# A change to a kernel

A Trainium2 kernel in raw Bass. Each change is traced through the code before it is run; then its result is given, and at the end why.

## The inputs

From the reference program:

~~~python
D_MODEL = 1024
BATCH = 1
SEQ = 1024
DEPTH = 1
DEC_BATCH = 8
DEC_SEQ = 4
PAST_LEN = 1024
PAGE_SIZE = 128
N_HEADS = 8
HEAD_DIM = 64
KV_HEADS = 4
ATT_WIDTH = N_HEADS * HEAD_DIM
IDX_HEADS = 8
IDX_DIM = 64
TOPK_MAX = 256
Q_BLOCK = 128
HG_HEADS = 4
HG_KDIM = 128
HG_VDIM = 128
HG_KWIDTH = HG_HEADS * HG_KDIM
HG_VWIDTH = HG_HEADS * HG_VDIM
HG_CHUNK = 64
D_FF = 2816
ROPE_THETA = 10000.0
NORM_EPS = 1e-6
_SEGMENTS = (ATT_WIDTH, KV_HEADS * HEAD_DIM, KV_HEADS * HEAD_DIM,
             IDX_HEADS * IDX_DIM, IDX_DIM, IDX_HEADS,
             HG_KWIDTH, HG_KWIDTH, HG_VWIDTH, HG_VWIDTH,
             D_MODEL, D_MODEL)
IN_COLS = sum(_SEGMENTS)
kernel_name = 'hybrid_dsa_hgrn2_macaron_step'
F32 = jnp.float32
~~~

The reference program's inputs, by name, type and shape:

~~~text
x_prompt: float32 [1, 1024, 1024]
x_sample: float32 [8, 4, 1024]
cache_k: float32 [1, 80, 128, 4, 64]
cache_v: float32 [1, 80, 128, 4, 64]
cache_idx_k: float32 [1, 80, 128, 64]
state_hgrn: float32 [1, 8, 4, 128, 128]
page_table: int32 [8, 8]
hg_lower_bound: float32 [2, 512]
ffn1_norm: float32 [1, 1024]
ffn1_w_gate: float32 [1, 1024, 2816]
ffn1_w_up: float32 [1, 1024, 2816]
ffn1_w_down: float32 [1, 2816, 1024]
mix_norm: float32 [1, 1024]
w_in: float32 [1, 1024, 5704]
q_norm: float32 [1, 64]
k_norm: float32 [1, 64]
hg_norm: float32 [1, 128]
w_branch_attn: float32 [1, 512, 1024]
w_branch_hgrn: float32 [1, 512, 1024]
w_out: float32 [1, 1024, 1024]
ffn2_norm: float32 [1, 1024]
ffn2_w_gate: float32 [1, 1024, 2816]
ffn2_w_up: float32 [1, 1024, 2816]
ffn2_w_down: float32 [1, 2816, 1024]
~~~

## The kernel

This version passes the check below. Parts that the changes do not touch are left out, as marked.

~~~python
import math
from contextlib import ExitStack
import numpy as np
import concourse.bass as bass
from concourse import mybir
from concourse.bass import DynSlice
F32 = mybir.dt.float32
F32R = mybir.dt.float32r
I32 = mybir.dt.int32
ACT = mybir.ActivationFunctionType
ALU = mybir.AluOpType
AX = mybir.AxisListType
P = 128
D = 1024
KD = D // P
SEQ = 1024
TILES = SEQ // P
TT = TILES + 1
DB, DT = 8, 4
NS = DB * DT
T = SEQ + NS
CH = 352
# ... lines 23 to 35 left out
        self.blocks = ExitStack()
# ... lines 37 to 41 left out
        for sem in self.cleared:
# ... lines 43 to 46 left out
    def sb(self, name, shape, dt=F32, side=None, align=32):
        return self.stack.enter_context(self.nc.sbuf_tensor(f"{self.tag}_{name}", shape, dt, side=side, align_bytes=align))
    def ps(self, name, shape, dt=F32):
        return self.stack.enter_context(self.nc.psum_tensor(f"{self.tag}_{name}", shape, dt))
    def sem(self, name):
        self.sems.append(self.nc.alloc_semaphore(name=f"{self.tag}_{name}"))
        return self.sems[-1]
# ... lines 54 to 56 left out
        for sem in Scope.retired:
# ... lines 58 to 63 left out
def idle_products(nc, out, ident, count):
    for _ in range(count):
        nc.tensor.matmul(out, ident[:, :], ident[:, :], start=True, stop=True)
# ... lines 67 to 70 left out
def feed_forward(nc, tag, xT, hhi, hlo, gain, w_gate, w_up, w_down, ident, ones, x_in=None, gain_row=None, next_gain=None,
                 y_out=None, constants=None, x_out=None):
# ... lines 73 to 133 left out
        def bank(i, j):
            return j % 3 if next_gain is not None and isinstance(i, int) and i == LAST else j % 4
# ... lines 136 to 139 left out
            def load(i, u, wait=True):
                if wait:
                    sp.wait_ge(w_lo_done, 6 * i + u - RAW + 1)
                if u < 4:
                    src = (wg, wu)[u % 2][:, :, DynSlice((2 * i + u // 2) * P, P)]
                    dst = raw[:, u % RAW, :].rearrange("p (k f) -> p k f", k=KD)
                else:
                    src = wd[DynSlice(2 * i + u - 4, 1)].rearrange("a p n -> (a p) n")
                    dst = raw[:, u % RAW, :]
                sp.dma_start(dst, src).then_inc(raw_loaded[u % RAW], 16)
# ... lines 150 to 264 left out
            def inverse_root(e):
                w = size(e % NCH)
                act.wait_ge(var_ready, e - E0 + 1)
                if e > E0:
                    act.wait_ge(scaled, 2 * (e - E0))
                nc.scalar.activation(root[:, 0:w], var[:, 0:w], ACT.Ln).then_inc(logged, 1)
                act.wait_ge(logged, e - E0 + 1)
                nc.scalar.activation(root[:, 0:w], root[:, 0:w], ACT.Exp, scale=-0.5).then_inc(rooted, 1)
# ... lines 273 to 725 left out
HD = 64
HEADS, KV = 8, 4
# ... lines 728 to 767 left out
        turned = s.ps("turned", [P, 2, 4, P])
# ... lines 769 to 797 left out
            def load(c):
                if c >= 2:
                    sp.wait_ge(w_lo_done, c - 1)
                w, at = width(c), CHUNKS[c][1]
                sp.dma_start(raw[:, c % 2, :, 0:w], wv[:, :, at:at + w]).then_inc(w_loaded[c % 2], 16)
# ... lines 803 to 861 left out
            def turn(m):
                if m < 0 or m >= M or not turns(m):
                    return
                x = count(turns, m)
                if x >= 2:
                    pe.wait_ge(kept_done, x - 1)
                pe.wait_ge(out_done, m + 1)
                for b in range(1 if kind(m) == "ki" else 2):
                    last = nc.tensor.transpose(turned[:, x % 2, b, :], out[:, m % 4, b * P:(b + 1) * P], ident[:, :])
                last.then_inc(turn_done, 1)
# ... lines 872 to 995 left out
SLABS = TILES - 2 + 1
# ... lines 997 to 1000 left out
SW = PAST + DT
# ... lines 1002 to 1028 left out
        part = relus[:, 2, :]
        big = s.ps("big", [P, 6 * 512])
        turned = s.ps("turned", [P, 2, 512])
        q_in = s.sem("q_in")
# ... lines 1033 to 1038 left out
        zeroed, spread_done = s.sem("zeroed"), s.sem("spread_done")
# ... lines 1040 to 1042 left out
        head_scored, relu_done, head_added, masked = (s.sem("head_scored"), s.sem("relu_done"), s.sem("head_added"),
                                                      s.sem("masked"))
# ... lines 1045 to 1253 left out
        def sections(engine, body, peel_last=False):
# ... lines 1255 to 1382 left out
def attention(nc, mixed_d, masks, pages, first_pages_in, table, qT_d, kT_d, v_prompt, v_sample, cache_k, cache_v, causal, own,
# ... lines 1384 to 1386 left out
    with Scope(nc, "att") as s:
# ... lines 1388 to 1411 left out
        bias = s.sb("bias", [P, 2])
        mass = s.sb("mass", [P, 2, HEADS])
        share = s.sb("share", [P, HEADS])
        heads = s.sb("heads", [P, HEADS * HD])
        big = s.ps("big", [P, 6 * 512])
        turned = s.ps("turned", [P, 2, 512])
# ... lines 1418 to 1420 left out
        zeroed, spread_done = s.sem("zeroed"), s.sem("spread_done")
# ... lines 1422 to 1426 left out
        scored, masked, top_done, bias_done, exp_done = (s.sem("scored"), s.sem("masked"), s.sem("top_done"),
                                                         s.sem("bias_done"), s.sem("exp_done"))
# ... lines 1429 to 1433 left out
        new_stored = s.sem("new_stored")
        q_in = s.sem("q_in")
# ... lines 1436 to 1438 left out
        SCALE = HD ** -0.5
# ... lines 1440 to 1484 left out
            def load_q(t):
                if t:
                    sp.wait_ge(lo_done, t + 2)
                for half in range(2):
                    sp.dma_start(q_raw[half * HD:(half + 1) * HD, :, :],
                                 qT_d[:, :, t * P:(t + 1) * P].rearrange("b (e p) t -> p (b e) t", e=2)).then_inc(q_in, 16)
            def store(t):
                sp.wait_ge(out_kept, t + 1)
                sp.dma_start(mixed_d[0:4, :, t * P:(t + 1) * P].rearrange("b p t -> p b t"), tile_out[:, t % 2, :, :]
                             ).then_inc(stored[t % 2], 16)
# ... lines 1495 to 1652 left out
        def _(act):
# ... lines 1654 to 1670 left out
            for a in range(len(steps) + 5):
                if a < len(steps):
# ... lines 1673 to 1681 left out
                    nc.scalar.activation(probs[:, a % 3, 0:n], logits[:, a % 2, 0:n], ACT.Exp, bias=bias[:, a % 2:a % 2 + 1],
                                         scale=SCALE, accum_out=mass[:, t % 2, h:h + 1]).then_inc(exp_done, 1)
# ... lines 1684 to 1704 left out
        def _(dve):
# ... lines 1706 to 1740 left out
            for a in range(len(steps) + 5):
                if a >= 11 and (a - 3) % HEADS == 0:
# ... lines 1743 to 1750 left out
                    half = HEADS * HD // 2
# ... lines 1752 to 1770 left out
                if 2 <= a <= len(steps) + 1:
# ... lines 1772 to 1776 left out
                    nc.vector.tensor_copy(probsT[:, a % 2, 0:n, :],
                                          turned[:, 0, 0:n * P].rearrange("p (a b) -> p a b", b=P)).then_inc(low_ready, 1)
HG = 4
LEVELS = [64, 32, 16, 8, 4, 2, 1]
NL = len(LEVELS) + 1
LATE = NL - 2
# ... lines 1783 to 1788 stand in the diff
        eG = s.sb("eG", [P, T])
        q_in = s.sb("q_in", [P, T])
        kd = s.sb("kd", [P, T])
        kk = s.sb("kk", [P, T])
        tiny = s.sb("tiny", [P, 1])
        logf = s.sb("logf", [P, T])
# ... lines 1795 to 1805 stand in the diff
        new_st = s.sb("new_st", [P, DB, P])
        oT = s.sb("oT", [P, T])
        rec = s.sb("rec", [P, T])
        sq = s.sb("sq", [P, UW])
        var = s.sb("var", [P, UW])
# ... lines 1811 to 1817 stand in the diff
        omlb = s.sb("omlb", [P, HG])
        lmax = s.sb("lmax", [P, HG])
# ... lines 1820 to 1829 stand in the diff
            return [s.sem(f"{name}{u}") for u in range(2)]
        f_loaded, k_loaded, q_loaded, hv_loaded, gate_loaded = (two("f_loaded"), two("k_loaded"), two("q_loaded"),
                                                                two("hv_loaded"), two("gate_loaded"))
        st_loaded, bound_in, reset_in, masks_in, gain_in, own_in = (s.sem("st_loaded"), s.sem("bound_in"), s.sem("reset_in"),
                                                                     s.sem("masks_in"), s.sem("gain_in"), s.sem("own_in"))
        bound_step, bound_exp, bound_ready = s.sem("bound_step"), s.sem("bound_exp"), s.sem("bound_ready")
        f_ready, log_ready, G_ready, eG_ready = s.sem("f_ready"), s.sem("log_ready"), s.sem("G_ready"), s.sem("eG_ready")
# ... lines 1837 to 1843 stand in the diff
        own_ready, new_done, new_scaled, new_ready, new_stored = (s.sem("own_ready"), s.sem("new_done"), s.sem("new_scaled"),
                                                                  s.sem("new_ready"), s.sem("new_stored"))
        S_stored, rec_stored = s.sem("S_stored"), two("rec_stored")
        squared, summed, var_ready, logged, rooted, multiplied, factor_ready, root_ready, normed, rec_ready = (
            s.sem("squared"), s.sem("summed"), s.sem("var_ready"), s.sem("logged"), s.sem("rooted"), s.sem("multiplied"),
            s.sem("factor_ready"), s.sem("root_ready"), s.sem("normed"), s.sem("rec_ready"))
        block = s.block()
        UNITS = 2 * HG
        CHUNKS_OF = (range(0, TILES // 2), range(TILES // 2, TT))
        COLS = (slice(0, SEQ // 2), slice(SEQ // 2, T))
        WIDTH = (SEQ // 2, T - SEQ // 2)
        def wait(engine, sem, value):
            if not isinstance(value, int) or value > 0:
                engine.wait_ge(sem, value)
# ... lines 1858 to 1884 stand in the diff
            b = LEVELS[n - 1]
            return x.rearrange("p (n b) -> p n b", b=2 * b)[:, :, late * b:late * b + b]
        def span(n, u):
            lo = COLS[u].start
            return slice(lo, COLS[u].stop if LEVELS[n - 1] <= 2 else lo + SEQ // 2)
        def within(n, u):
            return slice(0, (span(n, u).stop - span(n, u).start) // 2)
        def side_by_side(n, u):
            lo = COLS[u].start // 2
            return slice(lo, lo + within(n, u).stop)
        def blocks(x, n):
            return x.rearrange("p (n b) -> p n b", b=LEVELS[n - 1])
# ... lines 1897 to 1904 stand in the diff
            def feat(b, h, u, dst, sem):
                sp.dma_start(dst[:, COLS[u]], feat_d[DynSlice(b + h, 1)][:, :, COLS[u]].rearrange("a p t -> (a p) t")
                             ).then_inc(sem[u], 16)
# ... lines 1908 to 1917 stand in the diff
                             hv_d[lo * P:lo * P + SEQ // 2, DynSlice(P * h, P)].rearrange("(n p) v -> p n v", p=P)
                             ).then_inc(hv_loaded[u], 16)
                if u == 1:
                    sp.dma_start(hv[0:NS, TILES, :], hv_d[SEQ:T, DynSlice(P * h, P)]).then_inc(hv_loaded[u], 16)
            def load_gate(h, u):
                wait(sp, rec_ready, 2 * h + u - 1)
                feat(4, h, u, gate, gate_loaded)
# ... lines 1925 to 1964 stand in the diff
            sp.wait_ge(S_stored, 16 * HG)
            sp.wait_ge(new_stored, 16 * HG)
        @block.gpsimd
        def _(pool):
# ... lines 1969 to 1979 left out
            def gated(h, u):
                V = 2 * h + u
# ... lines 1982 to 1995 stand in the diff
            refine(HG - 1, 1)
            gated(HG - 1, 1)
        @block.scalar
        def _(act):
# ... lines 2000 to 2003 left out
            def logs(h, u):
                U = 2 * h + u
# ... lines 2006 to 2015 stand in the diff
                wait(act, S_ready, TILES * (h - 1) + TILES // 2 * (u + 1))
                wait(act, q_in_ready, U - 1)
                if u == 1:
                    wait(act, new_scaled, h)
                nc.scalar.activation(eG[:, COLS[u]], G[:, COLS[u]], ACT.Exp).then_inc(eG_ready, 1)
            def decays(h, u, passes):
                U = 2 * h + u
                lo = COLS[u].start
                for n in passes:
                    act.wait_ge(dist_ready, LATE * U + max(n, 1))
                    if n == 0:
                        wait(act, kd_turned, chunks_through(h - 1, u))
                        if u == 1:
                            e = kd[:, SEQ:T]
                            nc.scalar.activation(e, e, ACT.Exp)
                        for c in range(TILES // 2):
                            end = lo + (c + 1) * P
# ... lines 2033 to 2039 stand in the diff
                            e = nc.scalar.activation(decay[:, 0, at:at + HD], G[:, x + HD:x + P], ACT.Exp,
                                                     bias=middle[:, u, c:c + 1])
                    else:
                        k = half(kL[:, n - 1, span(n, u)], n, 0)
# ... lines 2044 to 2046 left out
                    e.then_inc(decay_ready, 1)
            def square(h, u):
                V, w = 2 * h + u, WIDTH[u]
                act.wait_ge(o_kept, chunks_through(h, u))
                wait(act, root_ready, V)
                nc.scalar.activation(sq[:, 0:w], oT[:, COLS[u]], ACT.Square, scale=float(P) ** -0.5).then_inc(squared, 1)
            def inverse_root(h, u):
                V, w = 2 * h + u, WIDTH[u]
                act.wait_ge(var_ready, V + 1)
                wait(act, normed, V)
                nc.scalar.activation(root[:, 0:w], var[:, 0:w], ACT.Ln).then_inc(logged, 1)
                act.wait_ge(logged, V + 1)
                nc.scalar.activation(root[:, 0:w], root[:, 0:w], ACT.Exp, scale=-0.5).then_inc(rooted, 1)
            def keep_kd(h, n):
                w = P if n < TILES else NS
                act.wait_ge(kd_turned, TT * h + n + 1)
                if n >= 2:
                    act.wait_ge(st_done, TILES * h + n - 1)
                else:
                    wait(act, st_done, TILES * h)
                    wait(act, new_done, h)
                nc.scalar.activation(kdT[0:w, n % 2, :], kd_ps[0:w, 0:P], ACT.Copy).then_inc(kdT_ready, 1)
            def keep_o(h, n):
# ... lines 2070 to 2103 stand in the diff
        def _(dve):
            nc.vector.memset(tiny[:, :], 1.0e-37).then_inc(tiny_set, 1)
# ... lines 2106 to 2111 left out
            nc.vector.tensor_tensor(lsum[:, :], lexp[:, 0, :], lexp[:, 1, :], ALU.add).then_inc(bound_step, 1)
# ... lines 2113 to 2119 left out
            def forget(h, u):
                dve.wait_ge(f_loaded[u], 16 * h + 16)
                nc.vector.tensor_scalar(f[:, COLS[u]], f[:, COLS[u]], omlb[:, DynSlice(h, 1)], lb[:, DynSlice(h, 1)],
                                        ALU.mult, ALU.add).then_inc(f_ready, 1)
            def scan(h, u):
                U = 2 * h + u
                dve.wait_ge(log_ready, U + 1)
                wait(dve, eG_ready, U - 1)
                wait(dve, decay_ready, (LATE + 1) * (U - 1))
                dve.wait_ge(reset_in, 16)
                nc.vector.tensor_tensor_scan(G[:, COLS[u]], reset[:, COLS[u]], logf[:, COLS[u]], 0.0, ALU.mult, ALU.add
                                             ).then_inc(G_ready, 1)
                dve.wait_ge(G_ready, U + 1)
            def distances(h, u, passes):
                U = 2 * h + u
                lo = COLS[u].start
                for n in passes:
                    if n == 0:
# ... lines 2138 to 2140 left out
                        dve.wait_ge(kk_ready, U + 1)
                        if u:
                            wait(dve, kd_turned, chunks_through(h - 1, u))
                            ends = G[:, SEQ:T].rearrange("p (n b) -> p n b", b=DT)[:, :, DT - 1:DT]
                            nc.vector.tensor_tensor(kd[:, SEQ:T].rearrange("p (n b) -> p n b", b=DT),
                                                    kk[:, SEQ:T].rearrange("p (n b) -> p n b", b=DT),
                                                    ends.broadcast_to([P, DB, DT]), ALU.add)
                        starts = G[:, lo:lo + SEQ // 2].rearrange("p (c t) -> p c t", t=P)[:, :, HD - 1]
                        last = nc.vector.tensor_scalar(middle[:, u, :], starts, -1.0, None, ALU.mult)
                    else:
                        b = LEVELS[n - 1]
# ... lines 2152 to 2158 stand in the diff
            def carried_queries(h, u):
                U = 2 * h + u
                dve.wait_ge(eG_ready, U + 1)
                dve.wait_ge(q_loaded[u], 16 * h + 16)
                wait(dve, o_done, chunks_through(h - 1, u))
                nc.vector.tensor_tensor(q_in[:, COLS[u]], q[:, COLS[u]], eG[:, COLS[u]], ALU.mult
                                        ).then_inc(q_in_ready, 1)
            def queries(h, u, passes):
# ... lines 2167 to 2214 stand in the diff
                ends = eG[:, SEQ:T].rearrange("p (b j) -> p b j", j=DT)[:, :, DT - 1:DT]
                nc.vector.tensor_tensor(new_st[:, :, :], st[:, :, :], ends.broadcast_to([P, DB, P]), ALU.mult
                                        ).then_inc(new_scaled, 1)
            def new_states(h):
                dve.wait_ge(new_scaled, h + 1)
                dve.wait_ge(new_done, h + 1)
                for x in range(2):
                    st_x = new_st[:, 4 * x:4 * x + 4, :]
                    new = nc.vector.tensor_tensor(st_x, st_x, sum_ps[:, x, :].rearrange("p (a b) -> p a b", b=P), ALU.add)
                new.then_inc(new_ready, 1)
            def variance(h, u):
# ... lines 2226 to 2232 left out
                nc.vector.tensor_scalar(v, total, 1.0 / P, EPS, ALU.mult, ALU.add).then_inc(var_ready, 1)
            def factor(h, u):
                V, w = 2 * h + u, WIDTH[u]
                dve.wait_ge(multiplied, 2 * V + 2)
                nc.vector.tensor_scalar(tmp[:, 0:w], tmp[:, 0:w], -0.5, 1.5, ALU.mult, ALU.add).then_inc(factor_ready, 1)
            def norm(h, u):
                V, w = 2 * h + u, WIDTH[u]
                dve.wait_ge(root_ready, V + 1)
                wait(dve, rec_stored[u], 16 * h)
# ... lines 2242 to 2278 stand in the diff
            norm(HG - 1, 1)
        @block.tensor
        def _(pe):
# ... lines 2282 to 2303 stand in the diff
                    pe.wait_ge(own_ready, h + 1)
                    for x in range(2):
                        last = nc.tensor.matmul(sum_ps[:, x, :], kdT[0:NS, n % 2, :],
                                                own_v[:, 4 * x:4 * x + 4, :].rearrange("p a b -> p (a b)"),
                                                start=True, stop=True)
# ... lines 2309 to 2321 stand in the diff
                        last = nc.tensor.matmul(o[:, DT * b:DT * (b + 1)], st[:, b, :],
                                                q_in[:, SEQ + DT * b:SEQ + DT * (b + 1)], start=False, stop=(b == DB - 1))
                last.then_inc(o_done, 1)
            def sums(h, u):
# ... lines 2326 to 2363 stand in the diff
    wr = w_hgrn.rearrange("(k p) n -> p k n", p=P)
    halves = raw[:, u, :].rearrange("p (m k f) -> p m k f", m=2, k=4)
# ... lines 2366 to 2369 left out
    engine.dma_start(halves[:, 1, :, :], wr[:, :, DynSlice(n * P, P)]).then_inc(w_loaded[u], 16)
def merge(nc, xT, x_in, mixed_d, feat_d, w_attn, w_hgrn, w_out, raw, w_loaded, ident):
    RING = 3
    with Scope(nc, "merge") as s:
# ... lines 2374 to 2381 left out
        both = s.sb("both", [P, 2, CH])
        ps = s.ps("ps", [P, 2, 2, 512])
# ... lines 2384 to 2397 left out
        def pairs(engine, body):
# ... lines 2399 to 2446 left out
        def _(act):
            def hi(u):
# ... lines 2449 to 2579 left out
        ident = s.sb("ident", [P, P])
        ones = s.sb("ones", [P, P])
        table = s.sb("table", [1, DB * PAGES], I32)
        w_loaded, x_in = [s.sem(f"w_loaded{u}") for u in range(2)], s.sem("x_in")
# ... lines 2584 to 2589 left out
                xT = x1.sb("xT", [P, KD, T], align=512)
# ... lines 2591 to 2605 left out
                masks = mix.sb("masks", [P, SLABS, SW], mybir.dt.bfloat16)
# ... lines 2607 to 2613 left out
            xT = rear.sb("xT", [P, KD, T], align=512)
# ... lines 2615 to 2637 left out
    half = HD // 2
# ... lines 2639 to 2652 left out
    levels = np.concatenate([((s_ // (2 * b) == t_ // (2 * b)) & (s_ % (2 * b) < b))[:, row[row % (2 * b) >= b]] for b in LEVELS]
                            + [s_ == t_], 1)
# ... lines 2655 to 2683 left out
~~~

## The check

Each version is built for the chip and then run in the instruction-level simulator with its race detector on. The run must end, and the outputs must be finite and agree with the reference within bounds. A version can fail by a data race, a semaphore race, a deadlock, NaN or inf, wrong values, a read of memory that it has not written, or a refusal by the build. The simulator fills memory that was never written with NaN and refuses most reads of bytes that still belong to an earlier tile. The race detector takes semaphore waits and drains, with what follows from them, as order. Queue order serves between TensorE's matmuls and transposes, except in the row-tile case below; on another engine it does not order a compute instruction's write after an earlier compute instruction's read, whatever the distance. It also counts as data races, when nothing orders them, two engines on one PSUM bank and 32-partition quadrant, reads included; two matmuls from different row tiles of one tiling mode into one bank and quadrant; and two Pool instructions in which different Q7 cores both read or both write the same 16 partitions, the cores being counted from each operand's start partition. A wait on an engine's compute instruction covers its earlier compute instructions. Most reads of SBUF or PSUM bytes last written under another tensor's name are refused, padding included.

## Change 1, to the kernel above

~~~diff
--- before.py
+++ after.py
@@ -1783,6 +1783,8 @@
 UW = SEQ // 2 + NS
 def recurrence(nc, mixed_d, feat_d, hv_d, state_in, state_prompt, state_sample, bound, hg_gain, resets, level_masks, owner,
                ident, ones, xT, x_d, x_in, w_raw, load_first):
+    RING = 4
+    HALF_AT = (0, 4 * HD)
     with Scope(nc, "hg") as s:
         f = s.sb("f", [P, T])
         G = s.sb("G", [P, T])
@@ -1795,11 +1797,12 @@
         decay = s.sb("decay", [P, LATE, UW // 2])
         q = s.sb("q", [P, T])
         qL = s.sb("qL", [P, NL - 1, T // 2])
+        k_in = s.sb("k_in", [P, T])
         kL = s.sb("kL", [P, LATE + 1, T])
         hv = s.sb("hv", [P, TT, P])
         st = s.sb("st", [P, DB, P])
         gate = s.sb("gate", [P, T])
-        attn = s.sb("attn", [P, 3, P])
+        attn = s.sb("attn", [P, 3, HALF_AT[1] + (NL - 5) * HD + P])
         kdT = s.sb("kdT", [P, 2, P])
         S = s.sb("S", [P, 2, P])
         own_v = s.sb("own_v", [NS, DB, P])
@@ -1811,7 +1814,7 @@
         root = s.sb("root", [P, UW])
         middle = s.sb("middle", [P, 2, TILES // 2])
         reset = s.sb("reset", [P, T])
-        masks = s.sb("masks", [P, (NL - 1) * HD + P], I32)
+        masks = s.sb("masks", [P, (NL - 1) * HD + P])
         own = s.sb("own", [NS, DB])
         lb_in = s.sb("lb_in", [P, 2, HG])
         lb = s.sb("lb", [P, HG])
@@ -1820,10 +1823,10 @@
         lexp = s.sb("lexp", [P, 2, HG])
         lsum = s.sb("lsum", [P, HG])
         gain = s.sb("gain", [P, 2])
-        pairs = s.ps("pairs", [P, 3, 512])
+        pairs = s.ps("pairs", [P, RING, 512])
         o_ps = s.ps("o_ps", [P, 512])
-        kd_ps = s.ps("kd_ps", [P, 512])
-        st_ps = s.ps("st_ps", [P, 512])
+        turned = s.ps("turned", [P, 512])
+        kd_ps, st_ps = turned[:, 0:P], turned[:, P:2 * P]
         sum_ps = s.ps("sum_ps", [P, 2, 512])
         tmp = sq
         def two(name):
@@ -1837,7 +1840,7 @@
         k_ready, q_in_ready, gain_ready = s.sem("k_ready"), s.sem("q_in_ready"), s.sem("gain_ready")
         dist_ready, decay_ready, qL_ready = s.sem("dist_ready"), s.sem("decay_ready"), s.sem("qL_ready")
         tiny_set, kk_logged, kk_ready = s.sem("tiny_set"), s.sem("kk_logged"), s.sem("kk_ready")
-        pairs_done, placed = s.sem("pairs_done"), s.sem("placed")
+        pairs_done, masked = s.sem("pairs_done"), s.sem("masked")
         zeroed = s.sem("zeroed")
         kd_turned, kdT_ready, o_done, o_kept = s.sem("kd_turned"), s.sem("kdT_ready"), s.sem("o_done"), s.sem("o_kept")
         st_done, S_ready = s.sem("st_done"), s.sem("S_ready")
@@ -1858,27 +1861,28 @@
         HALVES = 2 * TILES + 1
         def halves_through(h, n):
             return HALVES * h + min(2 * n + 2, HALVES)
-        def placed_through(h, i):
-            h, i = (h, i) if i >= 0 else (h - 1, HALVES + i)
-            return (4 * HALVES - 1) * h + min(4 * i + 4, 4 * HALVES - 1)
-        def bank(h, i):
-            return (HALVES * h + i) % 3
+        def masked_through(h, i):
+            return HALVES * h + i + 1
         def halves_of(n):
             return ((2 * n, 0), (2 * n + 1, 1)) if n < TILES else ((2 * n, 1),)
         def chunks_through(h, u):
             return TT * h + CHUNKS_OF[u][-1] + 1
         def heads(engine, unit):
             def both(h, first=False, last=False):
-                unit(h, 0, (h, 1), None if first else (h - 1, 1))
-                unit(h, 1, None if last else (h + 1, 0), (h, 0))
+                unit(h, 0, (h, 1), None if first else (h - 1, 1), None if last else (h + 1, 0))
+                unit(h, 1, None if last else (h + 1, 0), (h, 0), None if last else (h + 1, 1))
             both(0, first=True)
             with engine.Fori(1, HG - 1) as h:
                 both(h)
             both(HG - 1, last=True)
         def heads_one_by_one(unit):
             for h in range(HG):
-                unit(h, 0, (h, 1), (h - 1, 1) if h else None)
-                unit(h, 1, (h + 1, 0) if h + 1 < HG else None, (h, 0))
+                later = h + 1 < HG
+                unit(h, 0, (h, 1), (h - 1, 1) if h else None, (h + 1, 0) if later else None)
+                unit(h, 1, (h + 1, 0) if later else None, (h, 0), (h + 1, 1) if later else None)
+        def following(h, u, after):
+            ends = [(after[0], CHUNKS_OF[after[1]][0])] if after else [None]
+            return list(zip(CHUNKS_OF[u], [(h, n) for n in CHUNKS_OF[u][1:]] + ends))
         def tile(n):
             return slice(n * P, (n + 1) * P) if n < TILES else slice(SEQ, T)
         def half(x, n, late):
@@ -1897,8 +1901,7 @@
         def products_of(n, x):
             w = P if n < TILES else NS
             levels = range(1, 5) if x == 0 else range(5 if n < TILES else NL - 2, NL)
-            out = [(y, i * w // 2, w // 2) for i, y in enumerate(levels)]
-            return out + [(NL, len(out) * w // 2, w)] * x
+            return [(y, (y - 1) * HD - HALF_AT[x], w // 2) for y in levels] + [(NL, (NL - 1) * HD - HALF_AT[1], w)] * x
         @block.sync
         def _(sp):
             sp.dma_start(lb_in[:, :, :], bound).then_inc(bound_in, 16)
@@ -1908,10 +1911,14 @@
             def load_f(h, u):
                 wait(sp, qL_ready, (NL - 1) * (2 * h + u - 1))
                 feat(8, h, u, f, f_loaded)
-            def load(h, u):
+            def load_k(h, u):
+                wait(sp, kk_logged, 2 * h + u - 1)
+                wait(sp, k_ready, 2 * h + u - 1)
+                feat(12, h, u, k_in, k_loaded)
+            def load_q(h, u):
                 wait(sp, pairs_done, halves_through(h - 1, CHUNKS_OF[u][-1]))
-                feat(12, h, u, kL[:, LATE, :], k_loaded)
                 feat(0, h, u, q, q_loaded)
+            def load_hv(h, u):
                 wait(sp, o_done, chunks_through(h - 1, u))
                 lo = u * TILES // 2
                 sp.dma_start(hv[:, lo:lo + TILES // 2, :],
@@ -1925,40 +1932,49 @@
             def load_state(h):
                 wait(sp, o_done, TT * h)
                 sp.dma_start(st[:, :, :], state_in[DynSlice(h, 1)].rearrange("a k b v -> (a k) b v")).then_inc(st_loaded, 16)
-            def store(h, u, waited=False):
-                if not waited:
-                    sp.wait_ge(rec_ready, 2 * h + u + 1)
+            def store(h, u):
+                sp.wait_ge(rec_ready, 2 * h + u + 1)
                 sp.dma_start(mixed_d[DynSlice(h + 4, 1)][:, :, COLS[u]].rearrange("a p t -> (a p) t"), rec[:, COLS[u]]
                              ).then_inc(rec_stored[u], 16)
+            def store_new(h):
+                sp.wait_ge(new_ready, h + 1)
+                sp.dma_start(state_sample[DynSlice(h, 1)].rearrange("a k b v -> (a k) b v"), new_st[:, :, :]
+                             ).then_inc(new_stored, 16)
             load_f(0, 0)
+            load_k(0, 0)
             sp.dma_start(reset[:, :], resets).then_inc(reset_in, 16)
-            load(0, 0)
+            load_q(0, 0)
             load_f(0, 1)
-            sp.dma_start(masks[:, :], level_masks.bitcast(I32)).then_inc(masks_in, 16)
+            load_hv(0, 0)
+            load_k(0, 1)
+            sp.dma_start(masks[:, :], level_masks).then_inc(masks_in, 16)
             sp.dma_start(gain[:, 0:1], hg_gain).then_inc(gain_in, 16)
             sp.dma_start(own[:, :], owner).then_inc(own_in, 16)
-            load_state(0)
+            load_q(0, 1)
             load_gate(0, 0)
-            sp.dma_start(xT[:, :, :], x_d).then_inc(x_in, 16)
-            def unit(h, u, after, before):
+            def unit(h, u, after, before, beyond):
+                if u == 0 and before:
+                    store_new(h - 1)
+                if u == 0:
+                    load_state(h)
                 if after:
-                    load(*after)
-                if after:
-                    load_gate(*after)
-                if before:
-                    store(*before, waited=after is not None)
-                if not isinstance(h, int) or h + 1 < HG:
-                    load_f(h + 1, u)
+                    load_hv(*after)
+                if u == 0 and not before:
+                    sp.dma_start(xT[:, :, :], x_d).then_inc(x_in, 16)
+                if beyond:
+                    load_f(*beyond)
+                    load_k(*beyond)
+                    load_q(*beyond)
                 if u == 1:
                     sp.wait_ge(S_ready, TILES * h + TILES)
                     sp.dma_start(state_prompt[DynSlice(h, 1)].rearrange("a k v -> (a k) v"), S[:, 1, :]
                                  ).then_inc(S_stored, 16)
-                    sp.wait_ge(new_ready, h + 1)
-                    sp.dma_start(state_sample[DynSlice(h, 1)].rearrange("a k b v -> (a k) b v"), new_st[:, :, :]
-                                 ).then_inc(new_stored, 16)
-                    if after:
-                        load_state(h + 1)
-            heads(sp, unit)
+                if before:
+                    store(*before)
+                if after:
+                    load_gate(*after)
+            heads_one_by_one(unit)
+            store_new(HG - 1)
             store(HG - 1, 1)
             for u in range(2):
                 sp.wait_ge(rec_stored[u], 16 * HG)
@@ -1982,14 +1998,14 @@
                 pool.wait_ge(normed, V + 1)
                 pool.wait_ge(gate_loaded[u], 16 * h + 16)
                 nc.gpsimd.tensor_tensor(rec[:, COLS[u]], rec[:, COLS[u]], gate[:, COLS[u]], ALU.mult).then_inc(rec_ready, 1)
-            def unit(h, u, after, before):
+            def unit(h, u, after, before, beyond):
                 if before:
                     newton(*before)
                     refine(*before)
                     gated(*before)
             for n in range(1, LATE + 1):
-                nc.gpsimd.memset(half(kL[:, n - 1, 0:span(n, 1).stop], n, 1), 0.0)
-            nc.gpsimd.memset(attn[:, :, :], 0.0).then_inc(zeroed, 1)
+                last = nc.gpsimd.memset(half(kL[:, n - 1, 0:span(n, 1).stop], n, 1), 0.0)
+            last.then_inc(zeroed, 1)
             load_first(pool)
             heads(pool, unit)
             newton(HG - 1, 1)
@@ -2006,10 +2022,12 @@
                 act.wait_ge(f_ready, U + 1)
                 nc.scalar.activation(logf[:, COLS[u]], f[:, COLS[u]], ACT.Ln).then_inc(log_ready, 1)
                 act.wait_ge(k_loaded[u], 16 * h + 16)
-                nc.scalar.activation(kL[:, LATE, COLS[u]], kL[:, LATE, COLS[u]], ACT.Copy,
-                                     scale=omlb[:, DynSlice(h, 1)]).then_inc(k_ready, 1)
-                act.wait_ge(k_ready, U + 1)
-                nc.scalar.activation(kk[:, COLS[u]], kL[:, LATE, COLS[u]], ACT.Ln, bias=tiny[:, 0:1]).then_inc(kk_logged, 1)
+                nc.scalar.activation(kk[:, COLS[u]], k_in[:, COLS[u]], ACT.Ln, scale=omlb[:, DynSlice(h, 1)],
+                                     bias=tiny[:, 0:1]).then_inc(kk_logged, 1)
+            def scaled_keys(h, u):
+                wait(act, pairs_done, halves_through(h - 1, CHUNKS_OF[u][-1]))
+                nc.scalar.activation(kL[:, LATE, COLS[u]], k_in[:, COLS[u]], ACT.Copy, scale=omlb[:, DynSlice(h, 1)]
+                                     ).then_inc(k_ready, 1)
             def total_decay(h, u):
                 U = 2 * h + u
                 act.wait_ge(G_ready, U + 1)
@@ -2033,7 +2051,7 @@
                             e = nc.scalar.activation(kd[:, end - P:end], kk[:, end - P:end], ACT.Exp, bias=G[:, end - 1:end])
                     elif n == 1:
                         wait(act, pairs_done, halves_through(h - 1, CHUNKS_OF[u][-1]))
-                        wait(act, qL_ready, (NL - 1) * (U - 1) + 1)
+                        wait(act, qL_ready, (NL - 1) * U)
                         for c in range(TILES // 2):
                             at, x = c * HD, lo + c * P
                             nc.scalar.activation(kL[:, 0, x:x + HD], kk[:, x:x + HD], ACT.Exp, bias=G[:, x + HD - 1:x + HD])
@@ -2070,34 +2088,40 @@
                 w = P if n < TILES else NS
                 act.wait_ge(o_done, TT * h + n + 1)
                 nc.scalar.activation(oT[:, tile(n)], o_ps[:, 0:w], ACT.Copy).then_inc(o_kept, 1)
-            def unit(h, u, after, before):
-                keep_kd(h, CHUNKS_OF[u][0])
+            def unit(h, u, after, before, beyond):
                 if before:
                     square(*before)
-                for j, n in enumerate(CHUNKS_OF[u]):
+                for j, (n, nxt) in enumerate(following(h, u, after)):
+                    if nxt:
+                        keep_kd(*nxt)
                     if after and j == 0:
-                        logs(*after)
+                        total_decay(*after)
+                        scaled_keys(*after)
                     if after and j == 1:
-                        decays(*after, (0,))
-                        total_decay(*after)
-                    if before and j == 1:
-                        inverse_root(*before)
+                        decays(*after, (3, 4))
                     if after and j == 2:
-                        decays(*after, range(3, LATE + 1))
+                        decays(*after, (1,))
+                    if beyond and n == CHUNKS_OF[u][-1]:
+                        logs(*beyond)
                     if j == 0:
                         wait(act, normed, 2 * h + u - 1)
                     keep_o(h, n)
-                    if n != CHUNKS_OF[u][-1]:
-                        keep_kd(h, n + 1)
+                    if after and j == 0:
+                        decays(*after, (0, 2))
+                    if before and j == 1:
+                        inverse_root(*before)
                     if after and j == 1:
-                        decays(*after, (1, 2))
+                        decays(*after, (5, 6))
             act.wait_ge(bound_ready, 2)
             act.wait_ge(tiny_set, 1)
             logs(0, 0)
+            scaled_keys(0, 0)
             decays(0, 0, (0,))
             total_decay(0, 0)
-            decays(0, 0, range(1, LATE + 1))
-            heads(act, unit)
+            decays(0, 0, (*range(2, LATE + 1), 1))
+            keep_kd(0, 0)
+            logs(0, 1)
+            heads_one_by_one(unit)
             square(HG - 1, 1)
             inverse_root(HG - 1, 1)
         @block.vector
@@ -2152,7 +2176,7 @@
                         x = span(n, u)
                         at = G[:, x].rearrange("p (n b) -> p n b", b=2 * b)[:, :, b - 1:b]
                         at = at.broadcast_to([P, (x.stop - x.start) // (2 * b), b])
-                        wait(dve, qL_ready, (NL - 1) * (U - 1) + n)
+                        wait(dve, qL_ready, (NL - 1) * U)
                         nc.vector.tensor_tensor(blocks(decay[:, n - 1, within(n, u)], n), half(G[:, x], n, 1), at, ALU.subtract)
                         last = nc.vector.tensor_tensor(half(kL[:, n - 1, x], n, 0), half(kk[:, x], n, 0), at, ALU.add)
                     last.then_inc(dist_ready, 1)
@@ -2167,48 +2191,53 @@
                 U = 2 * h + u
                 for n in passes:
                     if n <= LATE:
-                        dve.wait_ge(decay_ready, (LATE + 1) * U + n + 1)
+                        dve.wait_ge(decay_ready, (LATE + 1) * U + (n if n > 1 else LATE + 1))
                         d = blocks(decay[:, n - 1, within(n, u)], n)
                     else:
                         dve.wait_ge(f_ready, U + 1)
                         d = half(f[:, span(n, u)], n, 1)
                     nc.vector.tensor_tensor(blocks(qL[:, n - 1, side_by_side(n, u)], n), half(q[:, span(n, u)], n, 1), d, ALU.mult
                                             ).then_inc(qL_ready, 1)
-            def chunk(h, n):
+            def mask(h, n):
                 w = P if n < TILES else NS
-                at = attn[0:w, n % 2 if n < TILES else 2, 0:w]
                 for i, x in halves_of(n):
                     dve.wait_ge(pairs_done, HALVES * h + i + 1)
-                    if x == 0 or n == TILES:
-                        wait(dve, o_done, TT * h + max(n - 1, 0))
-                    if h == 0 and n == 0 and x == 0:
+                    if x == 0:
+                        wait(dve, o_done, TT * h + n - (2 if n < 2 else 1))
+                    elif n == TILES:
+                        wait(dve, o_done, TT * h)
+                    if h == 0 and i == 0:
                         dve.wait_ge(masks_in, 16)
-                        dve.wait_ge(zeroed, 1)
-                    for j, (y, lo, c) in enumerate(products_of(n, x)):
-                        product, mask = pairs[0:w, bank(h, i), lo:lo + c], masks[0:w, (y - 1) * HD:(y - 1) * HD + c]
-                        wait(dve, placed, placed_through(h, i - 1) + j)
-                        if y < NL:
-                            place = nc.vector.copy_predicated(half(at, y, 1), blocks(mask, y), blocks(product, y))
-                        else:
-                            place = nc.vector.copy_predicated(at, mask, product)
-                        place.then_inc(placed, 1)
-                if n < TILES:
-                    dve.wait_ge(st_done, TILES * h + n + 1)
-                    wait(dve, S_ready, TILES * h + n)
-                    wait(dve, o_done, TT * h + n)
-                    if n == 1:
-                        wait(dve, S_stored, 16 * h)
-                    if n:
-                        nc.vector.scalar_tensor_tensor(S[:, n % 2, :], S[:, (n + 1) % 2, :], eG[:, n * P + P - 1:n * P + P],
-                                                       st_ps[:, 0:P], ALU.mult, ALU.add).then_inc(S_ready, 1)
+                    to, product = attn[0:w, n % 2 if n < TILES else 2, HALF_AT[x]:], pairs[0:w, i % RING, :]
+                    kept = masks[0:w, HALF_AT[x]:]
+                    if n < TILES:
+                        c = (4 if x == 0 else NL - 3) * HD
+                        last = nc.vector.tensor_tensor(to[:, 0:c], product[:, 0:c], kept[:, 0:c], ALU.mult)
                     else:
-                        nc.vector.tensor_copy(S[:, 0, :], st_ps[:, 0:P]).then_inc(S_ready, 1)
+                        lo, hi = (products_of(n, x)[y][1] for y in (0, 2))
+                        def levels(t):
+                            return t[:, lo:hi].rearrange("p (y c) -> p y c", c=HD)[:, :, 0:NS // 2]
+                        nc.vector.tensor_tensor(levels(to), levels(product), levels(kept), ALU.mult)
+                        last = nc.vector.tensor_tensor(to[:, hi:hi + NS], product[:, hi:hi + NS], kept[:, hi:hi + NS], ALU.mult)
+                    last.then_inc(masked, 1)
+            def state(h, n):
+                dve.wait_ge(st_done, TILES * h + n + 1)
+                wait(dve, S_ready, TILES * h + n)
+                wait(dve, o_done, TT * h + n - (1 if n == 0 else 0))
+                if n == 1:
+                    wait(dve, S_stored, 16 * h)
+                if n:
+                    nc.vector.scalar_tensor_tensor(S[:, n % 2, :], S[:, (n + 1) % 2, :], eG[:, n * P + P - 1:n * P + P],
+                                                   st_ps, ALU.mult, ALU.add).then_inc(S_ready, 1)
+                else:
+                    nc.vector.tensor_copy(S[:, 0, :], st_ps).then_inc(S_ready, 1)
             def own_values(h):
                 dve.wait_ge(hv_loaded[1], 32 * h + 32)
                 dve.wait_ge(own_in, 16)
                 wait(dve, new_done, h)
                 nc.vector.tensor_tensor(own_v[:, :, :], hv[0:NS, TILES:TT, :].broadcast_to([NS, DB, P]),
                                         own[:, :].unsqueeze(2).broadcast_to([NS, DB, P]), ALU.mult).then_inc(own_ready, 1)
+            def decayed_states(h):
                 dve.wait_ge(st_loaded, 16 * h + 16)
                 wait(dve, new_stored, 16 * h)
                 wait(dve, new_ready, h)
@@ -2242,37 +2271,53 @@
                 dve.wait_ge(gain_ready, 1)
                 nc.vector.scalar_tensor_tensor(rec[:, COLS[u]], oT[:, COLS[u]], gain[:, 1:2], root[:, 0:w], ALU.mult,
                                                ALU.mult).then_inc(normed, 1)
-            def unit(h, u, after, before):
-                for j, n in enumerate(CHUNKS_OF[u]):
+            def unit(h, u, after, before, beyond):
+                for j, (n, nxt) in enumerate(following(h, u, after)):
+                    if n < TILES:
+                        state(h, n)
+                    else:
+                        new_states(h)
                     if after and j == 0:
-                        forget(*after)
-                    if u == 1 and j == 0:
-                        own_values(h)
-                    if after and j == 1:
-                        scan(*after)
                         distances(*after, (0, 2))
                     if before and j == 1:
                         variance(*before)
+                    if after and j == 1:
+                        distances(*after, (5, 6))
+                    if u == 1 and j == 2:
+                        own_values(h)
                     if after and j == 2:
-                        distances(*after, range(3, LATE + 1))
+                        queries(*after, (4, 5, 6))
+                    if u == 1 and j == 3:
+                        decayed_states(h)
+                    if u == 0 and j == 3 and beyond:
+                        forget(*beyond)
+                    if nxt:
+                        mask(*nxt)
+                    if after and j == 0:
+                        distances(*after, (3, 4))
+                    if after and j == 1:
                         carried_queries(*after)
-                        queries(*after, (1, 2))
+                        queries(*after, (2, 3))
                     if before and j == 2:
                         factor(*before)
-                    if after and j == 3:
-                        queries(*after, range(3, NL))
+                    if after and j == 2:
+                        queries(*after, (7, 1))
+                    if u == 1 and j == 3 and beyond:
+                        forget(*beyond)
+                    if beyond and n == CHUNKS_OF[u][-1]:
+                        scan(*beyond)
                     if before and j == 3:
                         norm(*before)
-                    chunk(h, n)
-                if u == 1:
-                    new_states(h)
             forget(0, 0)
             scan(0, 0)
             distances(0, 0, (0, *range(2, LATE + 1)))
             carried_queries(0, 0)
-            queries(0, 0, range(1, NL))
+            queries(0, 0, (*range(2, LATE + 1), LATE + 1, 1))
+            forget(0, 1)
+            mask(0, 0)
             dve.wait_ge(gain_in, 16)
             nc.vector.tensor_scalar(gain[:, 1:2], gain[:, 0:1], float(P) ** -0.5, None, ALU.mult).then_inc(gain_ready, 1)
+            scan(0, 1)
             heads_one_by_one(unit)
             variance(HG - 1, 1)
             factor(HG - 1, 1)
@@ -2282,22 +2327,25 @@
             def pair_products(h, n):
                 w = P if n < TILES else NS
                 for i, x in halves_of(n):
-                    if h or i >= 3:
-                        pe.wait_ge(placed, placed_through(h, i - 3))
+                    if i < RING:
+                        wait(pe, masked, masked_through(h - 1, HALVES - 1))
+                    else:
+                        pe.wait_ge(masked, masked_through(h, i - RING))
                     for y, lo, c in products_of(n, x):
                         moving = qL[:, y - 1, n * HD:n * HD + c] if y < NL else q[:, tile(n)]
-                        last = nc.tensor.matmul(pairs[0:w, bank(h, i), lo:lo + c], kL[:, min(y - 1, LATE), tile(n)], moving,
+                        last = nc.tensor.matmul(pairs[0:w, i % RING, lo:lo + c], kL[:, min(y - 1, LATE), tile(n)], moving,
                                                 start=True, stop=True)
                     last.then_inc(pairs_done, 1)
             def turn(h, n):
                 w = P if n < TILES else NS
                 wait(pe, kdT_ready, TT * h + n)
-                nc.tensor.transpose(kd_ps[0:w, 0:P], kd[:, tile(n)], ident[:, :]).then_inc(kd_turned, 1)
+                wait(pe, S_ready, TILES * h + n)
+                nc.tensor.transpose(kd_ps[0:w, :], kd[:, tile(n)], ident[:, :]).then_inc(kd_turned, 1)
             def states(h, n):
                 pe.wait_ge(kdT_ready, TT * h + n + 1)
                 if n < TILES:
                     wait(pe, S_ready, TILES * h + n)
-                    nc.tensor.matmul(st_ps[:, 0:P], kdT[:, n % 2, :], hv[:, n, :], start=True, stop=True
+                    nc.tensor.matmul(st_ps, kdT[:, n % 2, :], hv[:, n, :], start=True, stop=True
                                      ).then_inc(st_done, 1)
                 else:
                     pe.wait_ge(var_ready, 2 * h + 1)
@@ -2309,13 +2357,21 @@
                     last.then_inc(new_done, 1)
             def outputs(h, n):
                 w = P if n < TILES else NS
-                pe.wait_ge(placed, placed_through(h, 2 * n + 1))
+                o, kept = o_ps[:, 0:w], attn[0:w, n % 2 if n < TILES else 2, :]
                 wait(pe, o_kept, TT * h + n)
-                o = o_ps
-                last = nc.tensor.matmul(o[:, 0:w], hv[0:w, n, :], attn[0:w, n % 2 if n < TILES else 2, 0:w], start=True, stop=(n == 0))
-                if 0 < n < TILES:
+                carried = 0 < n < TILES
+                if carried:
                     pe.wait_ge(S_ready, TILES * h + n)
-                    last = nc.tensor.matmul(o[:, 0:w], S[:, (n + 1) % 2, :], q_in[:, tile(n)], start=False, stop=True)
+                    nc.tensor.matmul(o, S[:, (n + 1) % 2, :], q_in[:, tile(n)], start=True, stop=False)
+                order = halves_of(n) if carried else halves_of(n)[::-1]
+                for i, x in order:
+                    pe.wait_ge(masked, masked_through(h, i))
+                    for y, lo, c in products_of(n, x)[::1 if carried else -1]:
+                        part = kept[:, HALF_AT[x] + lo:HALF_AT[x] + lo + c]
+                        if y == NL:
+                            last = nc.tensor.matmul(o, hv[0:w, n, :], part, start=not carried, stop=carried)
+                        else:
+                            last = nc.tensor.matmul(half(o, y, 1), hv[0:w, n, :], blocks(part, y), start=False, stop=(n == 0 and y == 1))
                 if n == TILES:
                     pe.wait_ge(st_loaded, 16 * h + 16)
                     for b in range(DB):
@@ -2326,38 +2382,38 @@
                 V, w = 2 * h + u, WIDTH[u]
                 pe.wait_ge(squared, V + 1)
                 wait(pe, var_ready, V)
-                wait(pe, new_ready, h + u)
+                if u == 1:
+                    pe.wait_ge(new_ready, h + 1)
                 for x in range(u + 1):
                     c = w // (u + 1)
                     last = nc.tensor.matmul(sum_ps[:, x, 0:c], ones[:, :], sq[:, x * c:(x + 1) * c], start=True, stop=True)
                 last.then_inc(summed, 1)
-            def unit_ready(h, u):
+            def ready(h, u):
                 U = 2 * h + u
+                pe.wait_ge(zeroed, 1)
                 pe.wait_ge(qL_ready, (NL - 1) * (U + 1))
                 pe.wait_ge(decay_ready, (LATE + 1) * (U + 1))
+                pe.wait_ge(k_ready, U + 1)
                 pe.wait_ge(q_in_ready, U + 1)
                 pe.wait_ge(hv_loaded[u], 16 * (u + 1) * (h + 1))
-            idle_products(nc, kd_ps[:, P:2 * P], ident, 60)
-            pe.wait_ge(zeroed, 1)
-            unit_ready(0, 0)
+            def unit(h, u, after, before, beyond):
+                for n, nxt in following(h, u, after):
+                    if nxt:
+                        if n == CHUNKS_OF[u][-1]:
+                            ready(*after)
+                        pair_products(*nxt)
+                        turn(*nxt)
+                    outputs(h, n)
+                    if nxt:
+                        states(*nxt)
+                    if before and n == CHUNKS_OF[u][0]:
+                        sums(*before)
+            idle_products(nc, sum_ps[:, 0, 0:P], ident, 60)
+            ready(0, 0)
+            turn(0, 0)
             pair_products(0, 0)
-            turn(0, 0)
             states(0, 0)
-            chunks = [(h, n) for h in range(HG) for n in range(TT)]
-            for (h, n), then in zip(chunks, chunks[1:] + [None]):
-                if then:
-                    if then[1] in (CHUNKS_OF[0][0], CHUNKS_OF[1][0]):
-                        unit_ready(then[0], int(then[1] > 0))
-                    pair_products(*then)
-                    idle_products(nc, kd_ps[:, P:2 * P], ident, 6)
-                outputs(h, n)
-                if then:
-                    turn(*then)
-                    states(*then)
-                if n == CHUNKS_OF[0][0] and h:
-                    sums(h - 1, 1)
-                if n == CHUNKS_OF[1][0]:
-                    sums(h, 0)
+            heads(pe, unit)
             sums(HG - 1, 1)
 def load_branch_weights(engine, w_attn, w_hgrn, raw, w_loaded, n, u):
     wa = w_attn.rearrange("(G g r d) n -> g d G r n", G=2, g=2, r=2)
~~~

### Trace

**Step 1. Hunks in order.**
- Setup: `RING = 4`, `HALF_AT = (0, 256)`, new `k_in`, wider `attn`, fp32 `masks`, four `pairs` banks, and `kd_ps`/`st_ps` put into one bank `turned`.
- Semaphores: `placed` becomes `masked`, one count per half, 17 a head. Units gain `beyond`; `following` is new. `products_of` takes the mask layout.
- SP: split loads, moved `load_state`, `store_new`, new order.
- Pool: the `attn` memset goes; `zeroed` follows the `kL` memsets.
- ACT: `logs` reads `k_in`; new `scaled_keys`; passes reordered to 0,2,3,4,5,6,1.
- DVE: `copy_predicated` becomes a multiply in `mask`; `state` is separate; `decayed_states` is split off.
- - **PE:** the masked parts are multiplied and accumulated in `o_ps`; `turn` gains an `S_ready` wait; `unit_ready` becomes `ready` and gains waits for `zeroed` and `k_ready`; the head loop becomes a Fori.

**Step 2. Space.** PSUM: 4+1+1+2 = 8 banks. SBUF in fp32 elements: thirteen T-wide tensors 13728, `kL` 7392, `qL` 3696, `decay` 1632, `hv` 1152, three of 1024, `attn` 1728, `kdT` and `S` 512, `sq/var/root` 1632, `masks` 576, small ones about 70. That is about 141 KB. `xT` adds 33.8 KB, and the other printed outer tensors are modest. The size of `raw` is not printed, but growth is only 9.6 KB, so no shortage shows.

**Step 3. Layout of a half.** NL=8, LATE=6. Half x=0 holds levels 1..4 at 0,64,128,192, and the mask multiply covers 256 columns. Half x=1 holds 5,6,7 at 0,64,128 and level 8 at 192..320, and c = 5·64 = 320. `attn` and `masks` are 576 wide, which is 256+320. For n=8: levels 6,7 at 64 and 128, 16 columns each, then 32 at 192. `levels(t)` takes 64:192 as 2×64 and keeps 0:16. Each column read from PSUM was written by a product, and each `attn` part PE reads was written by the multiply. The lost memset therefore leaves no unwritten read.

**Step 4. Can 0 times a product be NaN?** Late halves of `kL` are zeroed, and `ready` has `pe.wait_ge(zeroed, 1)`. The last memset covers the earlier Pool ones. Early halves are exponentials about a block's midpoint, and `qL` uses G minus that midpoint. The lines forming `kk` minus G are left out, but both factors depend on their own block alone, so a masked-out pair has no larger factor than a kept one. `kL[:, LATE]` is plain scaled keys. The products stay finite.

**Step 5. Accumulation in `o_ps`.** n=3: `S` product start=True on 128 columns, then levels 1..7 into `half(o, y, 1)`, then level 8 with stop. n=0: reversed, level 8 starts over all columns, and level 1 stops. n=8: level 8 start over 32 columns, 7, 6, then the `st` products. The skill's PSUM page says start clears the bits of the bank; only one start occurs per group, and it covers every later column. Moving shapes match: y=6, w=32 gives 8 blocks of 2 on both sides. The multiply in `mask` has one PSUM input, which is legal on VectorE.

**Step 6. Shared bank `turned`.** Does DVE reading `st_ps` meet ACT reading `kd_ps`, or PE writing? `turn(h,n+1)` waits `S_ready` 8h+n+1, so `state(n)` has read. ACT reads after `kd_turned`. `states(n+1)` waits `kdT_ready`, so ACT has read. DVE `state(n+1)` waits `st_done`. At the head's end, `turn(h+1,0)` waits `kdT_ready` 9(h+1) and `S_ready` 8(h+1). A strict chain; no overlap.

**Step 7. `pairs` and `attn` rings.** Half i≥4 waits masked 17h+i-3, which is half i-4. Halves 0..3 wait for the whole previous head, so half 16 in bank 0 is clear. `mask(h,n)`: n=0 waits `o_done` 9h-2 (chunk 6, slot 0); n=1 waits 9h-1 (chunk 7, slot 1); n=5 waits 9h+4 (chunk 3); n=8 waits 9h (slot 2). All exact. `state(h,0)` waits 9h-1, chunk 7, the last reader of `S[:,0]`. Correct.

**Step 8. Pass counts.** ACT order 0,2,3,4,5,6,1: `queries` n=2 waits count 2, n=6 waits 6, n=1 waits 7. DVE distances 0,2,3,4,5,6 give six counts, and `dist_ready` 6U+n fits. `decay` is shared by both halves of a head, and the wait is now `(NL - 1) * U`, all queries of unit U-1. This covers the changed order.

**Step 9. Early scan and logs.** `scan(beyond)` overwrites G of the current unit's columns. It waits `decay_ready` 7(U-1), and those decays waited `dist_ready`, so DVE and ACT readers are ordered. `logs` writes `kk` after `f_ready` U+1. `forget` of that unit follows DVE queries that waited the old decays, so ACT's own earlier reads of `kk` are ordered by semaphores and not by queue. `k_in` is reloaded after `kk_logged` and `k_ready` reach U-1, both readers. `scaled_keys` follows `logs` of its unit, which waited `k_loaded`, and waits `pairs_done`.

**Step 10. `eG`, `q`, `qL`.** `total_decay(h+1,0)` waits `S_ready` 8h+4 and `q_in_ready`; for u=1 also `new_scaled`. `load_q` waits pairs of the same columns; `queries` come after `carried_queries`, which waits `q_loaded`, so `qL` is free. `hv` row 8 is reloaded after `o_done` 9h; PE's `states(8)` had waited `own_ready`, so the DVE read is done.

**Step 11. State loads.** `load_state(h)` waits only `o_done` 9h, while DVE `decayed_states(h-1)` reads `st`. Is this lost? `store_new(h-1)` stands before it on SP and waits `new_ready` h, which covers that read. For h=0 there is none.

**Step 12. `sum_ps`.** `sums(h,0)` lost `wait(pe, new_ready, h)`. `sums(h-1,1)` earlier on PE waited `new_ready` h, so it holds. `states(8)` waits `var_ready` 2h+1. The idle products go there before any reader.

**Step 13. Deadlock, unit (h,1).** j=0: DVE `state(4)` needs states issued earlier; PE `turn(5)` needs it; ACT `keep_kd` follows. `sums` runs after `states(5)`, and `variance` is at j=1. `own_values` j=2 and `variance` j=1 precede `states(8)` at PE's n=7. At n=8 PE `ready` needs queries 7,1 (DVE j=2), decays (ACT j=2), and `load_hv` with `o_done` 9h+4; none needs output 8. `forget` j=3 needs `load_f`, which waits queries of the current unit. `logs` at j=4 waits `keep_kd(h+1,0)`, which PE reaches. `scan` then runs. Unit (h,0), j=3, goes likewise: `norm` comes after `scan`, and ACT `inverse_root` ran at j=1. Prologue: PE `turn`, pairs, states; DVE `mask(0,0)` then `scan(0,1)`; ACT `keep_kd(0,0)` then `logs(0,1)`, fed by `forget(0,1)`. No cycle.

**Step 14. DMA counts.** Each of `f/k/q/gate/hv_loaded` has its next load held behind a consumer that waited for the previous full count. `hv_loaded[1]` is only awaited at multiples of 32. No mixed increments.

**Step 15. Weighing.** No fault stands. The riskiest new access is the shared bank `turned`, closed by `wait(pe, S_ready, TILES * h + n)` in `turn`. Unseen lines in `distances` and the Pool functions leave some doubt. The forecast is a pass.

Verdict before the run: it passes the check (chance of passing: 80 in 100).

### Result

The version passed the check.

## Why change 1 passed

A near version failed with a data race:

~~~text
PsumBankConflict: PSUM bank conflict (core 0): DVE READ(hg_turned) and the earlier PE WRITE(hg_turned) both use PSUM bank 5, partitions 0-31, and nothing orders them: the earlier instruction is PE instruction #10852 and engine DVE is only synchronized with PE instructions through #10851.
Prior Instruction I-16788 :  PE Matmult wait:S[hg_kdT_ready]>=1 out=[dt.float32@hg_turned_set:[[512, 128], [1, 128]]] in=[dt.float32@core_ident_set:[[128, 128], [1, 128]], dt.float32@hg_kd_set+128:[[1056, 128], [1, 128]]] start_tensor_calc=True stop_tensor_calc=True is_transpose=True tile_size=(128, 128) tile_position=(0, 0)  update:S[hg_kd_turned]++1
[cut]
~~~

From that version to this one:

~~~diff
--- before.py
+++ after.py
@@ -1825,7 +1825,7 @@
         gain = s.sb("gain", [P, 2])
         pairs = s.ps("pairs", [P, RING, 512])
-        o_ps = s.ps("o_ps", [P, 2, 256])
+        o_ps = s.ps("o_ps", [P, 512])
         turned = s.ps("turned", [P, 512])
-        kd_ps, st_ps, unread = turned[:, 0:P], turned[:, P:2 * P], turned[:, 2 * P:3 * P]
+        kd_ps, st_ps = turned[:, 0:P], turned[:, P:2 * P]
         sum_ps = s.ps("sum_ps", [P, 2, 512])
         tmp = sq
@@ -2088,5 +2088,5 @@
                 w = P if n < TILES else NS
                 act.wait_ge(o_done, TT * h + n + 1)
-                nc.scalar.activation(oT[:, tile(n)], o_ps[:, n % 2, 0:w], ACT.Copy).then_inc(o_kept, 1)
+                nc.scalar.activation(oT[:, tile(n)], o_ps[:, 0:w], ACT.Copy).then_inc(o_kept, 1)
             def unit(h, u, after, before, beyond):
                 if before:
@@ -2340,4 +2340,5 @@
                 w = P if n < TILES else NS
                 wait(pe, kdT_ready, TT * h + n)
+                wait(pe, S_ready, TILES * h + n)
                 nc.tensor.transpose(kd_ps[0:w, :], kd[:, tile(n)], ident[:, :]).then_inc(kd_turned, 1)
             def states(h, n):
@@ -2357,6 +2358,6 @@
             def outputs(h, n):
                 w = P if n < TILES else NS
-                o, kept = o_ps[:, n % 2, 0:w], attn[0:w, n % 2 if n < TILES else 2, :]
-                wait(pe, o_kept, TT * h + n - (1 if n > 1 else 0))
+                o, kept = o_ps[:, 0:w], attn[0:w, n % 2 if n < TILES else 2, :]
+                wait(pe, o_kept, TT * h + n)
                 carried = 0 < n < TILES
                 if carried:
@@ -2401,6 +2402,6 @@
                         if n == CHUNKS_OF[u][-1]:
                             ready(*after)
+                        pair_products(*nxt)
                         turn(*nxt)
-                        pair_products(*nxt)
                     outputs(h, n)
                     if nxt:
@@ -2408,5 +2409,5 @@
                     if before and n == CHUNKS_OF[u][0]:
                         sums(*before)
-            idle_products(nc, unread, ident, 60)
+            idle_products(nc, sum_ps[:, 0, 0:P], ident, 60)
             ready(0, 0)
             turn(0, 0)
~~~

The easiest break is the shared bank: `kd_ps, st_ps = turned[:, 0:P], turned[:, P:2 * P]`. DVE reads `st_ps` in `state(h, n)`, and PE writes `kd_ps` in `turn(h, n + 1)`. The columns differ, but the given check counts two engines in one bank and quadrant as a race, and the PSUM page says such accesses collide.

`wait(pe, S_ready, TILES * h + n)` in `turn` closes it. For chunk n+1 it asks for 8h+n+1, the count after `state(h, n)`.

The near version lacks that line. Its message names a PE transpose that waits `S[hg_kdT_ready]>=1` and reads `hg_kd_set+128`: that is `turn(0, 1)`. The DVE instruction is not named; likely it is the `tensor_copy` of `state(0, 0)`. That read waits only for `st_done` 1, which fits "synchronized with PE instructions through #10851", one short of #10852, because the near order issues `turn(*nxt)` straight after `states(0, 0)`. Moving `pair_products` first gives no order by itself.

The other direction holds too: `states` waits `kdT_ready` before writing, and ACT reads only after `kd_turned`. Across heads, `turn(h + 1, 0)` waits 9(h+1) and 8(h+1).

The trace in hindsight. Step 6 decided it: it found the exact pair of the near version's race, and step 15 named the same line as the closing one. Step 4 rested partly on left-out lines, as it said; step 2 lacked the size of `raw`, and step 15 left doubt over unseen lines in `distances` and the Pool functions. The simulator pass settles these for the check: the build fits and the outputs are finite and within bounds. It settles nothing about the chip.

To carry over. When two PSUM tensors are packed into one bank and share a 32-partition quadrant, check every pair of engines over the whole bank, and require that any two accesses by different engines, reads included, are ordered, as here by semaphore waits, even where columns are disjoint.
